# Cross-attention query projection: second panel computed with joined high and low activation parts, with its evacuation shared between ScalarE and VectorE

A Trainium2 kernel in raw Bass, reviewed for correctness before it was run.

## The reference

~~~python
import math
import jax, jax.numpy as jnp
from jax import lax
import numpy as np
D_MODEL = 2048
BATCH = 1
SEQ = 256
DEPTH = 1
MEM_LEN = 256
MEM_HEADS = 4
MEM_HEAD_DIM = D_MODEL // MEM_HEADS
BLOCK_Q = 128
SB_HEADS = 8
SB_HEAD_DIM = D_MODEL // 16
SB_WIDTH = SB_HEADS * SB_HEAD_DIM
DIFF_HEADS = 8
DIFF_V_DIM = D_MODEL // 16
DIFF_QK_DIM = DIFF_V_DIM // 2
DIFF_Q_WIDTH = DIFF_HEADS * 2 * DIFF_QK_DIM
DIFF_WIDTH = DIFF_HEADS * DIFF_V_DIM
MIX_WIDTH = SB_WIDTH + DIFF_WIDTH
IN_SPLITS = (SB_WIDTH, SB_WIDTH, SB_WIDTH, DIFF_Q_WIDTH, DIFF_Q_WIDTH, DIFF_WIDTH)
IN_WIDTH = sum(IN_SPLITS)
ROPE_DIM = DIFF_QK_DIM // 4
ROPE_THETA = 500000.0
PEER_HEADS = 8
N_KEYS = 128
N_EXPERTS = N_KEYS * N_KEYS
PEER_TOPK = 16
PEER_QUERY_DIM = 256
PEER_HALF = PEER_QUERY_DIM // 2
PEER_TOKEN_BLOCK = 128
LN_EPS = 1e-5
RMS_EPS = 1e-6
DEEPNORM_ALPHA = (2 * DEPTH) ** 0.25
DEEPNORM_BETA = (8 * DEPTH) ** -0.25
kernel_name = "hybrid_stickbreak_diffattn_peer_deepnorm"
def layer_norm(x, g, b):
    xf = x.astype(jnp.float32)
    mu = jnp.mean(xf, axis=-1, keepdims=True)
    var = jnp.mean(jnp.square(xf - mu), axis=-1, keepdims=True)
    return ((xf - mu) * lax.rsqrt(var + LN_EPS) * g.astype(jnp.float32)
            + b.astype(jnp.float32)).astype(x.dtype)
def rms_norm(x, g):
    xf = x.astype(jnp.float32)
    xf = xf * lax.rsqrt(jnp.mean(jnp.square(xf), axis=-1, keepdims=True) + RMS_EPS)
    return (xf * g.astype(jnp.float32)).astype(x.dtype)
def rope_partial(t, positions):
    half = ROPE_DIM // 2
    inv_freq = jnp.power(ROPE_THETA, -jnp.arange(half, dtype=jnp.float32) * 2.0 / ROPE_DIM)
    ang = positions.astype(jnp.float32)[:, None] * inv_freq[None, :]
    cos = jnp.cos(ang).astype(t.dtype)
    sin = jnp.sin(ang).astype(t.dtype)
    t1 = t[..., :half]
    t2 = t[..., half:ROPE_DIM]
    rest = t[..., ROPE_DIM:]
    return jnp.concatenate([t1 * cos - t2 * sin, t2 * cos + t1 * sin, rest], axis=-1)
def to_query_blocks(t):
    b, h, s, d = t.shape
    return t.reshape(b, h, s // BLOCK_Q, BLOCK_Q, d).transpose(2, 0, 1, 3, 4)
def from_query_blocks(o):
    nb, b, h, q, d = o.shape
    return o.transpose(1, 0, 3, 2, 4).reshape(b, nb * q, h, d)
def stick_breaking_attention(q, k, v):
    s_len, d = q.shape[2], q.shape[3]
    scale = 1.0 / math.sqrt(d)
    key_pos = jnp.arange(s_len)
    starts = jnp.arange(s_len // BLOCK_Q) * BLOCK_Q
    def block(args):
        qb, start = args
        z = jnp.einsum('bhqd,bhkd->bhqk', qb, k).astype(jnp.float32) * scale
        q_pos = start + jnp.arange(BLOCK_Q)
        before = key_pos[None, :] < q_pos[:, None]
        log_beta = jax.nn.log_sigmoid(z)
        log_keep = jnp.where(before, jax.nn.log_sigmoid(-z), 0.0)
        log_stick = lax.cumsum(log_keep, axis=3, reverse=True) - log_keep
        w = jnp.where(before, jnp.exp(log_beta + log_stick), 0.0)
        return jnp.einsum('bhqk,bhkd->bhqd', w.astype(v.dtype), v)
    return from_query_blocks(lax.map(block, (to_query_blocks(q), starts)))
def differential_attention(q1, k1, q2, k2, v, lam):
    s_len = q1.shape[2]
    scale = 1.0 / math.sqrt(DIFF_QK_DIM)
    key_pos = jnp.arange(s_len)
    starts = jnp.arange(s_len // BLOCK_Q) * BLOCK_Q
    def block(args):
        q1b, q2b, start = args
        q_pos = start + jnp.arange(BLOCK_Q)
        causal = key_pos[None, :] <= q_pos[:, None]
        s1 = jnp.einsum('bhqd,bhkd->bhqk', q1b, k1).astype(jnp.float32) * scale
        s2 = jnp.einsum('bhqd,bhkd->bhqk', q2b, k2).astype(jnp.float32) * scale
        p1 = jax.nn.softmax(jnp.where(causal, s1, -jnp.inf), axis=-1)
        p2 = jax.nn.softmax(jnp.where(causal, s2, -jnp.inf), axis=-1)
        w = p1 - lam * p2
        return jnp.einsum('bhqk,bhkd->bhqd', w.astype(v.dtype), v)
    out = lax.map(block, (to_query_blocks(q1), to_query_blocks(q2), starts))
    return from_query_blocks(out)
def hybrid_mixer(x, positions, w_in, sb_norm_gain, df_lambda, df_subln_gain, w_o, lambda_init):
    b, s, _ = x.shape
    proj = x @ w_in
    offsets = list(np.cumsum(IN_SPLITS)[:-1])
    sb_q, sb_k, sb_v, df_q, df_k, df_v = jnp.split(proj, offsets, axis=-1)
    def heads(t, h, d):
        return t.reshape(b, s, h, d).transpose(0, 2, 1, 3)
    sb_o = stick_breaking_attention(heads(sb_q, SB_HEADS, SB_HEAD_DIM),
                                    heads(sb_k, SB_HEADS, SB_HEAD_DIM),
                                    heads(sb_v, SB_HEADS, SB_HEAD_DIM))
    sb_o = rms_norm(sb_o, sb_norm_gain)
    dq = df_q.reshape(b, s, DIFF_HEADS, 2, DIFF_QK_DIM).transpose(3, 0, 2, 1, 4)
    dk = df_k.reshape(b, s, DIFF_HEADS, 2, DIFF_QK_DIM).transpose(3, 0, 2, 1, 4)
    q1, q2 = rope_partial(dq[0], positions), rope_partial(dq[1], positions)
    k1, k2 = rope_partial(dk[0], positions), rope_partial(dk[1], positions)
    lf = df_lambda.astype(jnp.float32)
    lam = (jnp.exp(jnp.sum(lf[0] * lf[1])) - jnp.exp(jnp.sum(lf[2] * lf[3]))
           + lambda_init)
    df_o = differential_attention(q1, k1, q2, k2, heads(df_v, DIFF_HEADS, DIFF_V_DIM), lam)
    df_o = rms_norm(df_o, df_subln_gain) * (1.0 - lambda_init)
    mixed = jnp.concatenate([sb_o.reshape(b, s, SB_WIDTH),
                             df_o.reshape(b, s, DIFF_WIDTH)], axis=-1)
    return mixed @ w_o
def memory_cross_attention(x, mem, w_mq, w_mkv, w_mo):
    b, s, _ = x.shape
    m = mem.shape[1]
    q = (x @ w_mq).reshape(b, s, MEM_HEADS, MEM_HEAD_DIM)
    kv = (mem @ w_mkv).reshape(b, m, 2, MEM_HEADS, MEM_HEAD_DIM)
    k, v = kv[:, :, 0], kv[:, :, 1]
    scores = jnp.einsum('bshd,bmhd->bhsm', q, k).astype(jnp.float32) / math.sqrt(MEM_HEAD_DIM)
    p = jax.nn.softmax(scores, axis=-1)
    o = jnp.einsum('bhsm,bmhd->bshd', p.astype(v.dtype), v).reshape(b, s, D_MODEL)
    return o @ w_mo
def peer_ffn(x, w_pq, sub_keys, expert_u, expert_v):
    b, s, d = x.shape
    q = (x @ w_pq).reshape(b, s, PEER_HEADS, 2, PEER_HALF)
    s1 = jnp.einsum('bshd,nd->bshn', q[..., 0, :], sub_keys[0]).astype(jnp.float32)
    s2 = jnp.einsum('bshd,nd->bshn', q[..., 1, :], sub_keys[1]).astype(jnp.float32)
    v1, i1 = lax.top_k(s1, PEER_TOPK)
    v2, i2 = lax.top_k(s2, PEER_TOPK)
    cand = (v1[..., :, None] + v2[..., None, :]).reshape(b, s, PEER_HEADS, PEER_TOPK * PEER_TOPK)
    cand_idx = (i1[..., :, None] * N_KEYS + i2[..., None, :]).reshape(
        b, s, PEER_HEADS, PEER_TOPK * PEER_TOPK)
    top, pos = lax.top_k(cand, PEER_TOPK)
    idx = jnp.take_along_axis(cand_idx, pos, axis=-1)
    g = jax.nn.softmax(top, axis=-1)
    n_blk = (b * s) // PEER_TOKEN_BLOCK
    xb = x.reshape(n_blk, PEER_TOKEN_BLOCK, d)
    ib = idx.reshape(n_blk, PEER_TOKEN_BLOCK, PEER_HEADS, PEER_TOPK)
    gb = g.reshape(n_blk, PEER_TOKEN_BLOCK, PEER_HEADS, PEER_TOPK)
    def block(args):
        xt, it, gt = args
        u = jnp.take(expert_u, it, axis=0)
        h = jnp.einsum('chkd,cd->chk', u, xt).astype(jnp.float32)
        a = gt * jax.nn.gelu(h, approximate=False)
        vv = jnp.take(expert_v, it, axis=0)
        return jnp.einsum('chk,chkd->cd', a.astype(x.dtype), vv)
    return lax.map(block, (xb, ib, gb)).reshape(b, s, d)
def setup_inputs(seed: int = 0) -> dict:
    key = jax.random.key(seed)
    ks = jax.random.split(key, 24)
    f32 = jnp.float32
    beta = DEEPNORM_BETA
    nrm = lambda k, shape: jax.random.normal(k, shape, dtype=f32)
    col_scale = jnp.concatenate([jnp.ones((2 * SB_WIDTH,), f32), beta * jnp.ones((SB_WIDTH,), f32),
                                 jnp.ones((2 * DIFF_Q_WIDTH,), f32), beta * jnp.ones((DIFF_WIDTH,), f32)])
    mkv_scale = jnp.concatenate([jnp.ones((D_MODEL,), f32), beta * jnp.ones((D_MODEL,), f32)])
    return {
        "x": nrm(ks[0], (BATCH, SEQ, D_MODEL)),
        "mem": nrm(ks[1], (BATCH, MEM_LEN, D_MODEL)),
        "w_in": nrm(ks[2], (DEPTH, D_MODEL, IN_WIDTH)) * (D_MODEL ** -0.5) * col_scale,
        "sb_norm_gain": 1.0 + 0.02 * nrm(ks[3], (DEPTH, SB_HEADS, SB_HEAD_DIM)),
        "df_lambda": 0.1 * nrm(ks[4], (DEPTH, 4, DIFF_QK_DIM)),
        "df_subln_gain": 1.0 + 0.02 * nrm(ks[5], (DEPTH, DIFF_V_DIM)),
        "w_o": nrm(ks[6], (DEPTH, MIX_WIDTH, D_MODEL)) * (MIX_WIDTH ** -0.5) * beta,
        "ln1_gain": 1.0 + 0.02 * nrm(ks[7], (DEPTH, D_MODEL)),
        "ln1_bias": 0.02 * nrm(ks[8], (DEPTH, D_MODEL)),
        "w_mq": nrm(ks[9], (DEPTH, D_MODEL, D_MODEL)) * (D_MODEL ** -0.5),
        "w_mkv": nrm(ks[10], (DEPTH, D_MODEL, 2 * D_MODEL)) * (D_MODEL ** -0.5) * mkv_scale,
        "w_mo": nrm(ks[11], (DEPTH, D_MODEL, D_MODEL)) * (D_MODEL ** -0.5) * beta,
        "ln2_gain": 1.0 + 0.02 * nrm(ks[12], (DEPTH, D_MODEL)),
        "ln2_bias": 0.02 * nrm(ks[13], (DEPTH, D_MODEL)),
        "w_pq": nrm(ks[14], (DEPTH, D_MODEL, PEER_HEADS * PEER_QUERY_DIM)) * (D_MODEL ** -0.5),
        "peer_sub_keys": nrm(ks[15], (DEPTH, 2, N_KEYS, PEER_HALF)) * (PEER_HALF ** -0.5),
        "peer_u": nrm(ks[16], (DEPTH, N_EXPERTS, D_MODEL)) * (D_MODEL ** -0.5),
        "peer_v": nrm(ks[17], (DEPTH, N_EXPERTS, D_MODEL)) * beta,
        "ln3_gain": 1.0 + 0.02 * nrm(ks[18], (DEPTH, D_MODEL)),
        "ln3_bias": 0.02 * nrm(ks[19], (DEPTH, D_MODEL)),
    }
def reference(x, mem, w_in, sb_norm_gain, df_lambda, df_subln_gain, w_o, ln1_gain, ln1_bias,
              w_mq, w_mkv, w_mo, ln2_gain, ln2_bias, w_pq, peer_sub_keys, peer_u, peer_v,
              ln3_gain, ln3_bias):
    positions = jnp.arange(x.shape[1])
    for l in range(DEPTH):
        lambda_init = 0.8 - 0.6 * math.exp(-0.3 * l)
        mix = hybrid_mixer(x, positions, w_in[l], sb_norm_gain[l], df_lambda[l],
                           df_subln_gain[l], w_o[l], lambda_init)
        x = layer_norm(DEEPNORM_ALPHA * x + mix, ln1_gain[l], ln1_bias[l])
        xa = memory_cross_attention(x, mem, w_mq[l], w_mkv[l], w_mo[l])
        x = layer_norm(DEEPNORM_ALPHA * x + xa, ln2_gain[l], ln2_bias[l])
        ff = peer_ffn(x, w_pq[l], peer_sub_keys[l], peer_u[l], peer_v[l])
        x = layer_norm(DEEPNORM_ALPHA * x + ff, ln3_gain[l], ln3_bias[l])
    return x
_drawn_inputs = setup_inputs
def setup_inputs(seed=0):
    import zlib
    import numpy as np
    out = dict(_drawn_inputs(seed))
    spreads = {}
    factors = {'df_lambda': 3.234,
     'ln3_gain': 23.036,
     'ln3_bias': 23.541,
     'df_subln_gain': 2.676,
     'sb_norm_gain': 2.927}
    for name, (base, spread) in spreads.items():
        noise = np.random.default_rng([zlib.crc32(name.encode()), seed]).standard_normal(out[name].shape)
        drawn = base * np.exp(spread * noise) if base else spread * noise
        out[name] = __import__('jax').numpy.asarray(drawn.astype(out[name].dtype))
    for name, factor in factors.items():
        out[name] = (out[name] * factor).astype(out[name].dtype)
    return out
~~~

## The kernel before

This version passed the check below.

Parts that the change does not touch are left out, as marked.

~~~python
import math
from collections import namedtuple
from contextlib import ExitStack
import concourse.bass as bass
from concourse import mybir
F32 = mybir.dt.float32
F32R = mybir.dt.float32r
U32 = mybir.dt.uint32
ALU = mybir.AluOpType
ACT = mybir.ActivationFunctionType
AX_X = mybir.AxisListType.X
P = 128
BANK = 512
NEG_BIG = -1.0e30
NEG_MAX = -3.0e38
ROPE_THETA = 500000.0
LAMBDA_INIT = 0.8 - 0.6 * math.exp(-0.3 * 0)
LN_EPS, RMS_EPS = 1e-5, 1e-6
ALPHA = 2.0 ** 0.25
class Steps:
    def __init__(self, eng, sem):
        self.eng, self.sem, self.base, self.n = eng, sem, 0, 0
# ... lines 23 to 33 left out
def layer_program(nc, x, mem, w_in, sb_gain, df_lambda, df_gain, w_o, ln1_g, ln1_b, w_mq, w_mkv,
                  w_mo, ln2_g, ln2_b, w_pq, sub_keys, peer_u, peer_v, ln3_g, ln3_b, rope, out):
    D = x.shape[2]
    NT = x.shape[1] // P
    T = NT * P
    KB = D // P
    SK = 2
    NS = KB // SK
    NP = D // BANK
    SBH, DH = sb_gain.shape[1], sb_gain.shape[2]
    SBW = SBH * DH
    QD = df_lambda.shape[2]
    ROT = rope.shape[1] // 2
    PH = w_pq.shape[2] // (2 * P)
    NKEY = sub_keys.shape[2]
    TOPK = 16
    MH = 4
    MB = KB // MH
    SB_SCALE, DF_SCALE, M_SCALE = DH ** -0.5, QD ** -0.5, (D // MH) ** -0.5
# ... lines 53 to 56 left out
    gates_dram = nc.dram_tensor("gates_scratch", (P * P * T,), F32, kind="Internal").ap()
    x2_dram = nc.dram_tensor("x2_scratch", (P, NT * D), F32, kind="Internal").ap()
    picked_dram = nc.dram_tensor("x2_picked_scratch", (16, D), F32, kind="Internal").ap()
    gates_by_one = gates_dram.rearrange("(e one) -> e one", one=1)
    gates_by_expert = gates_dram.rearrange("(e t) -> e t", t=T)
    with ExitStack() as ctx:
        def sb(name, cols, dt=F32):
            return ctx.enter_context(nc.sbuf_tensor(name, [P, cols], dt))
        def sem(name):
            return ctx.enter_context(nc.semaphore(name))
        RC = NT * D
        RAW, SPLIT = 8, 4
        SC = SK * BANK
        base = -(-nc.sbuf_base // 32) * 32
        TEMPS = 5632
        MASKS = 3 * P + T
        arena = sb("arena", 7 * RC + (RAW + 2 * SPLIT) * SC + TEMPS + MASKS + SBW)
        def at(name, col, cols, dt=F32):
            return nc.alloc_sbuf_tensor_at(name, [P, cols], dt, offset=base + 4 * col)
        RING = (RAW + 2 * SPLIT) * SC
        HOME = {n: RING + s * RC for s, n in enumerate((2, 4, 6, 0, 1, 3, 5))}
        TA = RING + 7 * RC
        r0, r1, r2, r3, r4, r5, r6 = [at(f"region{n}", HOME[n], RC) for n in range(7)]
        p1, p3 = [at(f"parts{n}", HOME[n], RC, F32R) for n in (1, 3)]
        p4_to_0 = at("parts4_to_0", HOME[4], HOME[0] + RC - HOME[4], F32R)[:, :]
        p4, p0 = p4_to_0[:, 0:RC], p4_to_0[:, 2 * RC:3 * RC]
        ring = at("weight_ring", 0, RING)
        ta = at("temps", TA, TEMPS)
        ta_parts = at("temp_parts", TA, TEMPS, F32R)
        sbg = at("sb_gains", TA + TEMPS, SBW)
        masks = at("masks", TA + TEMPS + SBW, MASKS)
        before, neg_after, neg_ones = [masks[:, n * P:(n + 1) * P] for n in range(3)]
        causal = masks[:, 3 * P:3 * P + T]
        split_ring = at("split_ring", RAW * SC, 2 * SPLIT * SC, F32R)
        def blocks(r):
            return r[:, :].rearrange("p (k t) -> p k t", k=KB)
        def rows(r):
            return r[:, :].rearrange("p (t n) -> p t n", t=NT)
        def parts(hi, lo):
            return [[r[:, k * T:(k + 1) * T] for k in range(KB)] for r in (hi, lo)]
        def mixed_rest(k):
            kind, b, hh = k // SBH, k % SBH // 2, k % 2
            c = kind * D + hh * SBW + b * T
            return p3[:, c:c + T]
        xT = memT = parts(p0, p4)
        x_lo_hi = p4_to_0.rearrange("p (m n) -> p m n", m=3)[:, 0:3:2, :]
        mixedT = [parts(p1, p3)[0], [mixed_rest(k) for k in range(KB)]]
        x1T = coT = x2T = parts(p1, p3)
        mixed_lo = p3[:, :].rearrange("p (m h n) -> p m h n", m=2, h=2)
        cqT = blocks(r0)
        def qk_tiles(n):
            return r1[:, n * 4 * T:(n + 1) * 4 * T].rearrange("p (b t) -> p b t", b=4)
        sb_v, df_v = rows(r2)[:, :, 0:SBW], rows(r2)[:, :, SBW:D]
        z1 = x1 = rows(r2)
        df_qk = rows(r3)
        gain_bias = [[r[:, n * D:(n + 1) * D] for n in range(2)] for r in (ta, r4)]
        x_in, mkT, x2 = rows(r5), blocks(r5), rows(r5)
        mem_in, mem_turned = r6[:, :], r5[:, :]
        mv, key_scores = rows(r6), rows(r6)
        def slots(r, n, first=0):
            return [r[:, (first + s) * SC:(first + s + 1) * SC] for s in range(n)]
        raw, w_hi, w_lo = slots(ring, RAW), slots(split_ring, SPLIT), slots(split_ring, SPLIT, SPLIT)
        UW = KB // 2 * P
        US = 3
        UNITS = 2 * NKEY
        SEARCHES = NT * PH
        EARLY = 3
        SPREAD = SEARCHES - EARLY
        PER = 18
        PICKED = 16
        GROUPED = P // PICKED
        ET = T - PICKED
        LINES = 2 * P * PICKED // P
        LINE_FROM, SUM_FROM, LINE_STEP = 26, 132, 3
        DOTS_AT, WEIGH_AT = 122, 130
        TURN_AT, RESIDUAL_AT = 174, 245
# ... lines 133 to 136 left out
        E = at("experts", 0, NKEY * ET)
        HALF = D // 2
        HALVES, FREE_V, HELD_V = 2 * NKEY, 2 * NKEY - 4, 4
        PASS_PAIRS, PAIRS = NKEY // 2, NKEY
        PAIR, OUT_T = 2 * ET, T
# ... lines 142 to 183 left out
        HR = ROT // 2
        k_st = ta[:, 0:512]
        df_st = ta[:, 512:1536].rearrange("p (t q c) -> p t q c", t=NT, q=2)
        ZC = 3 * P
# ... lines 188 to 216 left out
        dss, drs = small[:, 17:21], small[:, 21:25]
        mx, nmx, dsum, rsum, c2 = [small[:, 25 + 8 * n:33 + 8 * n] for n in range(5)]
        stats = small[:, 65:113].rearrange("p (t q c) -> p t q c", t=NT, c=6)
        row_sums, row_sum, neg_mean, square_sum = small[:, 65:69], small[:, 69:70], small[:, 70:71], small[:, 71:72]
        mvar = small[:, 113:117].rearrange("p (t c) -> p t c", t=NT)
        veps, rstd = small[:, 117:119], small[:, 119:121]
        ps = ctx.enter_context(nc.psum_tensor("ps", [P, 8, BANK], F32))
        def bank(b, n=1):
            return ps[:, b:b + n, :].rearrange("p b c -> p (b c)")
        x_landed = [sem(f"x_landed{q}") for q in range(NP)]
        mem_landed, small_landed = sem("mem_landed"), sem("small_landed")
        w_landed = [sem(f"w_landed{s}") for s in range(RAW)]
        hi_ready, lo_ready, w_used = sem("hi_ready"), sem("lo_ready"), sem("w_used")
        first_half_done = sem("first_half_done")
        pool_step, dve_step, act_step = sem("pool_step"), sem("dve_step"), sem("act_step")
        consts_ready = sem("consts_ready")
        turned, turned_hi, turned_taken = sem("turned"), sem("turned_hi"), sem("turned_taken")
        proj_taken = sem("proj_taken")
        qk_copied = sem("qk_copied")
        roped = sem("roped")
        k_staged, df_staged = sem("k_staged"), sem("df_staged")
        z_ready, dfT_ready, dfT_copied = sem("z_ready"), sem("dfT_ready"), sem("dfT_copied")
        e_ready, sp_ready = sem("e_ready"), sem("sp_ready")
        s_ready, stick_ready = sem("s_ready"), sem("stick_ready")
        smax_ready, p_ready, wexp_in, wexp_out = sem("smax_ready"), sem("p_ready"), sem("wexp_in"), sem("wexp_out")
        w_ready, pw_ready = sem("w_ready"), sem("pw_ready")
        o_ready, pT_ready, pT_copied = sem("o_ready"), sem("pT_ready"), sem("pT_copied")
        ss_ready, ms_ready, rms_ready, o_normed = sem("ss_ready"), sem("ms_ready"), sem("rms_ready"), sem("o_normed")
        do_ready, oT_ready, oT_hi, oT_copied = sem("do_ready"), sem("oT_ready"), sem("oT_hi"), sem("oT_copied")
        z_landed, gb_landed = sem("z_landed"), sem("gb_landed")
        var_ready, rstd_ready, x_ready = sem("var_ready"), sem("rstd_ready"), sem("x_ready")
        cs_ready, cmax_ready, cp_ready, cn_ready = sem("cs_ready"), sem("cmax_ready"), sem("cp_ready"), sem("cn_ready")
        cT_ready, cT_copied = sem("cT_ready"), sem("cT_copied")
        co_ready, co_hi, co_copied = sem("co_ready"), sem("co_hi"), sem("co_copied")
        keys_landed, keysT_ready, keysT_copied = sem("keys_landed"), sem("keysT_ready"), sem("keysT_copied")
        ks_ready, ks_copied = sem("ks_ready"), sem("ks_copied")
        spilled, x2_spilled, x2_landed = sem("spilled"), sem("x2_spilled"), sem("x2_landed")
# ... lines 254 to 273 left out
        PS = 2 * NS
        IN_PAIRS = w_in.shape[2] // (2 * BANK)
        MKV0 = IN_PAIRS
        MEM_PANELS = w_mkv.shape[2] // BANK - 1
        WO_AT = 2 * MKV0 + MEM_PANELS
        MV_AT = WO_AT + NP
# ... lines 280 to 282 left out
        BODIES = SBH // 2
        CREDIT = 2
        CHUNKS = ((0, 4, 8, 11, 13, 14), (14, 16, 20, 24, 26, 26), (26, 28, 32, 36, 39, 40), (40, 44, 48, 52, 55, 56))
        HELD = 3
        QUARTERED = [2 * MKV0 <= at < WO_AT or at == MV_AT or at >= 2 * PQ0 for at in range(2 * PQ0 + NP)]
        LANDED = [sum(64 if four else 16 for four in QUARTERED[:at + 1]) for at in range(2 * PQ0 + NP)]
        block = ctx.enter_context(nc.Block())
        @block.sync
        def _(sp):
            def load_x(qs):
                for q in qs:
                    cols = slice(q * BANK, (q + 1) * BANK)
                    sp.dma_start(x_in[:, :, cols], x_rows[:, :, cols]).then_inc(x_landed[q], 16)
            def load_pair(w, i, pair, first=False):
                for j in range(PS):
                    if not (first and j < RAW):
                        sp.wait_ge(lo_ready, pair * PS + (j + 1 - RAW))
                    cols = w[0][:, bass.ds(i * 2 * BANK + (j // NS) * BANK, BANK)]
                    src = cols.rearrange("(s k p) n -> s p k n", s=NS, p=P)[j % NS]
# ... lines 302 to 305 left out
            def load_panel(w, q, at):
                for j in range(NS):
                    sp.wait_ge(lo_ready, at * NS + (j + 1 - RAW))
                    src = w[0][:, q * BANK:(q + 1) * BANK].rearrange("(s k p) n -> s p k n", s=NS, p=P)[j]
                    sp.dma_start(raw[j].rearrange("p (k n) -> p k n", k=SK), src).then_inc(w_landed[j], 16)
            def load_panel_by_quarters(w, cols, at):
                rows_of = w[0].rearrange("(q k s) n -> q s k n", q=4, k=KB)
                for j in range(NS):
                    sp.wait_ge(lo_ready, at * NS + (j + 1 - RAW))
                    for q in range(4):
                        dst = raw[j][32 * q:32 * q + 32, :].rearrange("p (k n) -> p k n", k=SK)
                        sp.dma_start(dst, rows_of[q][:, SK * j:SK * j + SK, cols]).then_inc(w_landed[j], 16)
            load_x([0])
            load_pair(w_in, 0, 0, first=True)
# ... lines 320 to 329 left out
            for w, first_pair in ((w_mq, MQ0), (w_mo, MO0)):
                with sp.Fori(0, w.shape[2] // (2 * BANK)) as i:
                    load_pair(w, i, i + first_pair)
            def load_query_weights(pair, js):
                rows_of = w_pq[0].rearrange("(m q k s) n -> m q s k n", m=2, q=4, k=KB // 2)
                for j in js:
                    sp.wait_ge(lo_ready, (PQ0 + pair) * PS + (j + 1 - RAW))
                    m, k = j % NS // 4, SK * (j % 4)
                    cols = slice((2 * pair + j // NS) * BANK, (2 * pair + j // NS + 1) * BANK)
                    for q in range(4):
                        dst = raw[j % RAW][32 * q:32 * q + 32, :].rearrange("p (k n) -> p k n", k=SK)
                        sp.dma_start(dst, rows_of[m][q][:, k:k + SK, cols]).then_inc(w_landed[j % RAW], 16)
            load_query_weights(0, range(12))
            sp.wait_ge(x_ready, 16)
# ... lines 344 to 412 left out
        def _(pe):
            def turn(src, group, nth):
# ... lines 415 to 420 left out
                m.then_inc(turned, 1)
            def part_products(kind, w, parts_of, nth, b0, opens=False, closes=False):
                for k in range(SK):
                    kk = nth * SK + k
# ... lines 425 to 435 left out
                return m
            def slices(kind, js, pair, acts, par, spare):
                b0 = 2 * par
                for j in js:
                    if j % NS == 0:
                        pe.wait_ge(proj_taken, pair * 2 + j // NS + CREDIT - spare)
                    pe.wait_ge(hi_ready, pair * PS + j + 1)
                    part_products(kind, w_hi[j % SPLIT], acts, j % NS, b0, opens=True)
                    pe.wait_ge(lo_ready, pair * PS + j + 1)
                    m = part_products(kind, w_lo[j % SPLIT], acts[:1], j % NS, b0, closes=True)
                    m.then_inc(w_used, 1)
            def joined_slices(js, pair, b0):
                for j in js:
                    if j % NS == 0:
                        pe.wait_ge(proj_taken, pair * 2 + j // NS + CREDIT - 1)
                    pe.wait_ge(hi_ready, pair * PS + j + 1)
                    for k in range(SK):
                        kk = j % NS * SK + k
                        for nb in range(4):
                            nc.tensor.matmul(ps[:, b0 + nb, :].rearrange("p (m t) -> p m t", m=2),
                                             w_hi[j % SPLIT][:, k * BANK + nb * P:k * BANK + (nb + 1) * P],
                                             x_lo_hi[:, :, kk * T:(kk + 1) * T], start=kk == 0, stop=False,
                                             skip_group_check=True)
                    pe.wait_ge(lo_ready, pair * PS + j + 1)
                    for k in range(SK):
                        kk = j % NS * SK + k
                        for nb in range(4):
                            m = nc.tensor.matmul(ps[:, b0 + nb, T:2 * T],
                                                 w_lo[j % SPLIT][:, k * BANK + nb * P:k * BANK + (nb + 1) * P],
                                                 xT[0][kk], start=False, stop=kk == KB - 1, skip_group_check=True)
                    m.then_inc(w_used, 1)
            def one_panel(kind, at, acts, par):
                slices(kind, range(at % 2 * NS, at % 2 * NS + NS), at // 2, acts, par, 1)
            def last_panel(at, acts, par, apart):
                b0 = 2 * par
                pair, end = at // 2, at % 2 * NS + NS
                ends = range(end - apart, end)
                slices("rows", range(end - NS, end - apart), pair, acts, par, 1)
                for t in range(NT):
                    for j in ends:
                        if t == 0:
                            pe.wait_ge(lo_ready, pair * PS + j + 1)
                        hi, lo = w_hi[j % SPLIT], w_lo[j % SPLIT]
                        for k in range(SK):
                            kk = j % NS * SK + k
                            a_hi, a_lo = acts[0][kk], acts[1][kk]
                            for n, (a, w) in enumerate(((a_hi, hi), (a_hi, lo), (a_lo, hi))):
                                m = nc.tensor.matmul(ps[:, b0 + t, :], a[:, t * P:(t + 1) * P],
                                                     w[:, k * BANK:(k + 1) * BANK], start=False,
                                                     stop=kk == KB - 1 and n == 2)
                        if t == NT - 1:
                            m.then_inc(w_used, 1)
                    if t == 0:
                        m.then_inc(first_half_done, 1)
            def panel(kind, s, pair, acts, flip=0):
                slices(kind, range(s * NS, (s + 1) * NS), pair, acts, s ^ flip, 1)
            def section(kind, first_pair, pairs, acts, flip=0):
# ... lines 493 to 524 left out
            def attention_body(b, chunks):
                pe.wait_ge(k_staged, b + 1)
                pe.wait_ge(oT_copied, b * 2 - 1 + CREDIT)
                pe.wait_ge(proj_taken, 2 * MKV0 - 1 + CREDIT)
                for hh in range(2):
                    q0 = (b * 2 + hh) * T
# ... lines 531 to 534 left out
                pe.wait_ge(df_staged, b + 1)
                pe.wait_ge(pT_copied, b * 2 + CREDIT)
                pe.wait_ge(turned_taken, 14)
                for hh in range(2):
# ... lines 539 to 545 left out
                pe.wait_ge(dfT_copied, b * 2 + 2)
                pe.wait_ge(o_normed, b * 2 + CREDIT)
                pe.wait_ge(oT_copied, b * 2 + CREDIT)
                for hh in range(2):
                    for first in range(2):
# ... lines 551 to 559 left out
                for hh in range(2):
# ... lines 561 to 563 left out
                    nc.tensor.matmul(ps[:, 2 + hh, P:T], neg_ones[:, :], sp_z[hh][:, T:ZC], start=False, stop=True,
                                     skip_group_check=True).then_inc(stick_ready, 1)
                memory_slices(chunks[1], chunks[2])
                for hh in range(2):
# ... lines 568 to 582 left out
                for hh in range(2):
                    pe.wait_ge(pT_copied, b * 2 + hh + 1 + CREDIT)
                    v0 = (b * 2 + hh) * DH + SBW
                    nc.tensor.matmul(ps[:, 6, hh * T:hh * T + P], pT[hh][:, 0:P], r2[:, bass.ds(v0, DH)],
# ... lines 587 to 591 left out
                m.then_inc(do_ready, 1)
                pe.wait_ge(o_normed, b * 2 + 1 + CREDIT)
                for c in range(4):
                    m = nc.tensor.transpose(ps[:, 2, c * P:(c + 1) * P], sb_n[:, c, :], ident[:, :])
                m.then_inc(oT_ready, 1)
                memory_slices(chunks[3], chunks[4])
                pe.wait_ge(o_normed, b * 2 + 2 + CREDIT)
                for c in range(4):
                    m = nc.tensor.transpose(ps[:, 7, c * P:(c + 1) * P], df_n[:, c, :], ident[:, :])
                m.then_inc(oT_ready, 1)
                memory_slices(chunks[4], chunks[5])
            for b in range(BODIES):
                attention_body(b, CHUNKS[b])
            pe.wait_ge(oT_copied, 2 * BODIES + CREDIT)
            for q in range(NP - 1):
                one_panel("rows", WO_AT + q, mixedT, (q + 1) % 2)
# ... lines 608 to 613 left out
            def turn_norm(src, nth, done, pair, acts, lead, turned_before=0):
# ... lines 615 to 617 left out
                for g in range(turned_before, lead):
                    turn_group(g)
                for g in range(8):
                    if g == 0:
                        pe.wait_ge(proj_taken, pair * 2 - 1 + CREDIT)
                    pe.wait_ge(turned_hi, nth + g + 1)
                    pe.wait_ge(hi_ready, pair * PS + g + 1)
                    part_products("cols", w_hi[g % SPLIT], acts[:1], g, 0, opens=True)
                    if lead == 1 and g < 7:
                        turn_group(g + 1)
                    pe.wait_ge(lo_ready, pair * PS + g + 1)
                    part_products("cols", w_lo[g % SPLIT], acts[:1], g, 0)
                    pe.wait_ge(turned_taken, nth + g + 1)
                    m = part_products("cols", w_hi[g % SPLIT], acts[1:], g, 0, closes=True)
                    m.then_inc(w_used, 1)
                    if lead == 2 and g + 2 < 8:
                        turn_group(g + 2)
            turn_norm(x1, 16, 0, MQ0, x1T, lead=2, turned_before=2)
            panel("cols", 1, MQ0, x1T)
            section("cols", MQ0 + 1, NP // 2 - 1, x1T)
            def cross_scores(h):
                pe.wait_ge(proj_taken, 2 * MO0 - int(h < MH - 1) + CREDIT)
                for t in range(NT):
                    for kb in range(MB):
                        m = nc.tensor.matmul(ps[:, 4 + h, t * T:(t + 1) * T], cqT[:, h * MB + kb, t * P:(t + 1) * P],
                                             mkT[:, h * MB + kb, :], start=kb == 0, stop=kb == MB - 1)
                m.then_inc(cs_ready, 1)
            def turn_shares(h):
                pe.wait_ge(cn_ready, h + 1)
                if h == 0:
                    pe.wait_ge(proj_taken, 2 * MO0 - 1 + CREDIT)
                for m_t in range(NT):
                    for t in range(NT):
                        m = nc.tensor.transpose(ps[:, h, m_t * T + t * P:m_t * T + (t + 1) * P],
                                                c_p[:, h, t, m_t * P:(m_t + 1) * P], ident[:, :])
                m.then_inc(cT_ready, 1)
            def cross_values(g):
# ... lines 655 to 691 left out
            def key_products(pair, s):
                pe.wait_ge(proj_taken, pair * 2 + s + 1 + CREDIT)
                pe.wait_ge(ks_copied, pair * 2 + s - 2 * PQ0 + CREDIT - 1)
                for t in range(NT):
                    for n in range(4):
# ... lines 697 to 738 left out
            for i in range(NKEY - (NKEY - done) % 3, NKEY):
                split_block(i, i % 3)
            def hi_tile(slot, e, b, tile, start=False):
                return nc.tensor.matmul(ps[:, tile, 0:PAIR], v_hi[slot][:, tile * P:(tile + 1) * P],
                                        e_pair[e][:, b * PAIR:(b + 1) * PAIR], start=start, stop=False,
# ... lines 744 to 838 left out
        def _(act):
# ... lines 840 to 901 left out
            for pair in range(2):
# ... lines 903 to 905 left out
                for s in range(2):
                    split_hi(pair, range(4 + 8 * s if pair + s else 8, 11 + 8 * s))
                    act.wait_ge(w_used, pair * PS + (s + 1) * NS)
                    nc.scalar.activation(qk_tiles(2 * pair + s), ps[:, 4 * s:4 * s + 4, 0:T], ACT.Copy).then_inc(qk_copied, 1)
                    split_hi(pair, [11 + 8 * s])
            section("rows", sb_v, 2, 1)
# ... lines 912 to 931 left out
            def attention_body(b, chunks):
                for hh in range(2):
                    act.wait_ge(dfT_ready, b * 2 + hh + 1)
                    nc.scalar.activation(dfT[hh], ps[:, 4 + hh, :], ACT.Copy).then_inc(dfT_copied, 1)
                middle = (chunks[0] + chunks[1]) // 2
                for hh in range(2):
# ... lines 938 to 963 left out
                for hh in range(2):
                    act.wait_ge(pT_ready, b * 2 + hh + 1)
                    nc.scalar.activation(pT[hh], ps[:, 4 + hh, 0:ZC], ACT.Copy).then_inc(pT_copied, 1)
                memory_ahead(chunks[2], chunks[3])
                act.wait_ge(do_ready, b + 1)
# ... lines 969 to 972 left out
                act.wait_ge(oT_ready, b * 2 + 1)
                nc.scalar.activation(p1[:, bass.ds(b * 2 * T, 2 * T)], ps[:, 2, :], ACT.Copy).then_inc(oT_hi, 1)
                memory_ahead(chunks[3], chunks[4])
                act.wait_ge(oT_ready, b * 2 + 2)
                nc.scalar.activation(p1[:, bass.ds(b * 2 * T + SBH * T, 2 * T)], ps[:, 7, :],
                                     ACT.Copy).then_inc(oT_hi, 1)
                memory_ahead(chunks[4], chunks[5])
            act.preload_act_table_set("natural_log_exp_and_others")
            for b in range(BODIES):
                attention_body(b, CHUNKS[b])
            for at in range(WO_AT, MV_AT):
                split_hi(at // 2, range(at % 2 * NS + 4, at % 2 * NS + NS + 4))
            split_hi(MV_AT // 2, range(MV_AT % 2 * NS + 4, MV_AT % 2 * NS + 10))
            copy_turned(p1, 16, [0])
            split_hi(MQ0, [2])
            copy_turned(p1, 16, [1])
            act.wait_ge(proj_taken, MV_AT + CREDIT)
            take("rows", mv, (NP - 1) * BANK, MV_AT // 2, MV_AT % 2, 2)
            split_hi(MQ0, [3])
            copy_turned_norm(16, MQ0, 2)
            for i in range(NP // 2):
                split_pair(i + MQ0, lambda s: take("cols", r0, (i * 2 + s) * 2 * BANK, i + MQ0, s, 2 * s),
                           first=4 if i else 8)
            def share_exps(h):
                act.wait_ge(cmax_ready, h + 1)
                for t in range(NT):
                    n = 2 * h + t
                    m = nc.scalar.activation(c_p[:, h, t, :], ps[:, 4 + h, t * T:(t + 1) * T], ACT.Exp,
                                             bias=nmx[:, n:n + 1], scale=M_SCALE, accum_out=dsum[:, n:n + 1])
                m.then_inc(cp_ready, 1)
            def copy_shares(h):
                act.wait_ge(cT_ready, h + 1)
                nc.scalar.activation(c_pT[:, h, :, :], ps[:, h, :].rearrange("p (m q) -> p m q", m=NT),
                                     ACT.Copy).then_inc(cT_copied, 1)
            for h in range(MH - 1):
                share_exps(h)
            copy_shares(0)
            share_exps(MH - 1)
            for h in range(1, MH):
                copy_shares(h)
            for g in range(KB // 2):
# ... lines 1014 to 1018 left out
            act.wait_ge(keysT_ready, 1)
            nc.scalar.activation(keysT[:, :], ps[:, 7, 0:2 * NKEY], ACT.Copy).then_inc(keysT_copied, 1)
            copy_turned_norm(24, PQ0)
            def copy_scores(n, tk, panels=NP):
                act.wait_ge(ks_copied, panels + CREDIT)
                nc.scalar.activation(tk.sc, r6[:, bass.ds(n * 2 * NKEY, 2 * NKEY)], ACT.Copy).then_inc(sc_ready, 1)
            def gate_exps(n, tk):
                act.wait_ge(top_ready, n + 1)
                nc.scalar.activation(tk.ntop, tk.top[:, 0:1], ACT.Copy, scale=-1.0).then_inc(ntop_ready, 1)
                act.wait_ge(ntop_ready, n + 1)
                nc.scalar.activation(tk.top, tk.top, ACT.Exp, bias=tk.ntop, accum_out=tk.gsum).then_inc(gexp_ready, 1)
            def gate_shares(n, tk):
                act.wait_ge(gexp_ready, n + 1)
                act.wait_ge(gsum_ready, n + 1)
                nc.scalar.activation(gate_all[:, bass.ds(n * TOPK, TOPK)], tk.top, ACT.Copy, scale=tk.gsum).then_inc(gate_ready, 1)
            def unit_hi(u, slot):
                act.wait_ge(u_turned, u + 1)
                nc.scalar.activation(u_hi[slot][:, :], u_t[slot][:, :], ACT.Copy).then_inc(u_hi_ready, 1)
            for i in range(NP // 2):
                def take_scores(s):
                    act.wait_ge(ks_ready, i * 2 + s + 1)
                    nc.scalar.activation(key_scores[:, :, bass.ds((i * 2 + s) * BANK, BANK)],
                                         ps[:, 4 + 2 * s:6 + 2 * s, :], ACT.Copy).then_inc(ks_copied, 1)
                def take_queries(s):
                    act.wait_ge(w_used, (PQ0 + i) * PS + (s + 1) * NS)
                    if s == 0:
                        act.wait_ge(ks_copied, i * 2 + CREDIT)
                    nc.scalar.activation(pq_st[s].rearrange("p b t -> p (b t)"), bank(2 * s, 2),
                                         ACT.Copy).then_inc(proj_taken, 1)
                if i == 0:
                    split_hi(PQ0, range(8, 11))
# ... lines 1050 to 1135 left out
            QUADS = PASS_PAIRS // 2
# ... lines 1137 to 1181 left out
        def _(pool):
# ... lines 1183 to 1202 left out
            ZW = 2048
# ... lines 1204 to 1336 left out
        def _(dve):
# ... lines 1338 to 1497 left out
            def residual(z, x_old, at):
                for q in range(NP if at == WO_AT else NP - 1):
# ... lines 1500 to 1503 left out
                    if q == NP - 1:
# ... lines 1505 to 1508 left out
                        steps.did(nc.vector.bn_stats(stats[:, 0, q, :], z[:, 0, cols]))
                        dve.wait_ge(w_used, pair * PS + (s + 1) * NS)
                        nc.vector.scalar_tensor_tensor(out=z[:, 1, cols], in0=x_old[:, 1, cols], scalar=ALPHA,
                                                       in1=ps[:, b0 + 1, :], op0=ALU.mult, op1=ALU.add).then_inc(proj_taken, 1)
                        split_lo(MV_AT // 2, [MV_AT % 2 * NS + 2])
                        dve.wait_ge(proj_taken, at + q + 1 + CREDIT)
                        steps.did(nc.vector.bn_stats(stats[:, 1, q, :], z[:, 1, cols]))
                        split_lo(MV_AT // 2, [MV_AT % 2 * NS + 3])
                        continue
                    dve.wait_ge(w_used, pair * PS + (s + 1) * NS)
                    for t in range(NT):
                        m = nc.vector.scalar_tensor_tensor(out=z[:, t, cols], in0=x_old[:, t, cols], scalar=ALPHA,
                                                           in1=ps[:, b0 + t, :], op0=ALU.mult, op1=ALU.add)
                        if t == NT - 1:
                            m.then_inc(proj_taken, 1)
                        else:
                            steps.did(m)
# ... lines 1526 to 1528 left out
                    for t in range(NT):
                        if t == NT - 1:
                            dve.wait_ge(proj_taken, at + q + 1 + CREDIT)
                        steps.did(nc.vector.bn_stats(stats[:, t, q, :], z[:, t, cols]))
            def pieces(a, g, nth):
# ... lines 1534 to 1576 left out
            def second_norm():
# ... lines 1578 to 1580 left out
                for t in range(NT):
                    if t == 0:
                        dve.wait_ge(first_half_done, 2)
                    else:
                        dve.wait_ge(w_used, (at + 1) * NS)
                    m = nc.vector.scalar_tensor_tensor(out=x1[:, t, cols], in0=x1[:, t, cols], scalar=ALPHA,
                                                       in1=ps[:, t, :], op0=ALU.mult, op1=ALU.add)
                    if t == 0:
                        chain(m)
                    else:
                        m.then_inc(proj_taken, 1)
                        dve.wait_ge(proj_taken, at + 1 + CREDIT)
                    chain(nc.vector.bn_stats(stats[:, t, NP - 1, :], x1[:, t, cols]))
                    chain(nc.vector.bn_aggr(mvar[:, t, :], stats[:, t].rearrange("p q c -> p (q c)")))
                    nc.vector.tensor_scalar(veps[:, t:t + 1], mvar[:, t, 1:2], LN_EPS, None, ALU.add).then_inc(var_ready, 1)
                    if t == 0:
                        dve.wait_ge(gb_landed, 32 + 16 + 128)
                    for g in range(2):
                        centred(x1, x2, 1, t, g)
                    dve.wait_ge(rstd_ready, 2 + t)
                    for g in range(2):
                        steps.wait(but=1 - g)
                        scaled_group(x2, 1, t, g)
                for g in range(8):
                    turned_lo((p1, p3), 24, [g])
                    if g < 7:
                        split_lo(PQ0, [g + 1])
                    if g < 6:
                        normalize(x1, x2, 1, g + 2)
            dve.wait_ge(z_landed, 16)
            residual(z1, z1, WO_AT)
            first_norm()
            split_lo(MQ0, range(8, 20))
            split_lo(MQ0 + 1, range(4, 20))
            def cross_max(h):
                dve.wait_ge(cs_ready, h + 1)
                chain(nc.vector.tensor_reduce(mx[:, 2 * h:2 * h + 2], ps[:, 4 + h, :].rearrange("p (t m) -> p t m", t=NT),
                                              AX_X, ALU.max))
                nc.vector.tensor_scalar(nmx[:, 2 * h:2 * h + 2], mx[:, 2 * h:2 * h + 2], -M_SCALE, None,
                                        ALU.mult).then_inc(cmax_ready, 1)
            def cross_shares(h):
                dve.wait_ge(cp_ready, h + 1)
                chain(nc.vector.reciprocal(rsum[:, 2 * h:2 * h + 2], dsum[:, 2 * h:2 * h + 2]))
                for t in range(NT):
                    m = nc.vector.tensor_scalar(c_p[:, h, t, :], c_p[:, h, t, :], rsum[:, 2 * h + t:2 * h + t + 1], None,
                                                ALU.mult)
                m.then_inc(cn_ready, 1)
            cross_max(0)
            for h in range(1, MH):
                cross_max(h)
                cross_shares(h - 1)
# ... lines 1632 to 1638 left out
            def turn_unit(u, slot, nth, held=True):
# ... lines 1640 to 1642 left out
                nc.vector.transpose(u_t[slot][:, :].rearrange("p (k c r) -> p c k r", k=KB // 2, c=4),
                                    u_raw[slot][:, :].rearrange("p (c k s) -> p c k s", c=4, k=KB // 2)).then_inc(u_turned, 1)
            def unit_lo(u, slot):
                dve.wait_ge(u_hi_ready, u + 1)
# ... lines 1647 to 1704 left out
            GROUPS = 13
# ... lines 1706 to 1915 left out
_INS = ["x", "mem", "w_in", "sb_norm_gain", "df_lambda", "df_subln_gain", "w_o", "ln1_gain", "ln1_bias",
# ... lines 1917 to 1925 left out
def kernel(**inputs):
# ... lines 1927 to 1933 left out
    args = [nc.dram_tensor(n, a.shape, mybir.dt.from_np(a.dtype), kind="ExternalInput").ap()
            for n, a in arrays.items()]
    out = nc.dram_tensor("out_dram", (1, tokens, width), F32, kind="ExternalOutput").ap()
# ... lines 1937 to 1939 left out
~~~

## The change

The second query panel of the first `w_mq` pair streams the high and low parts of `x1` as one 512-column moving operand. Each high weight block then needs one matmul where it needed two, and the panel fills PSUM banks 4 to 7. ScalarE copies the high half of each bank into head 1's place in `cqT`, and VectorE adds the low half from PSUM. VectorE's add then counts the panel as taken, so the rest of the `proj_taken` bookkeeping keeps its numbers.

~~~diff
--- before.py
+++ after.py
@@ -77,8 +77,9 @@
         HOME = {n: RING + s * RC for s, n in enumerate((2, 4, 6, 0, 1, 3, 5))}
         TA = RING + 7 * RC
         r0, r1, r2, r3, r4, r5, r6 = [at(f"region{n}", HOME[n], RC) for n in range(7)]
         p1, p3 = [at(f"parts{n}", HOME[n], RC, F32R) for n in (1, 3)]
+        p1_p3 = at("parts1_and_3", HOME[1], 2 * RC, F32R)
         p4_to_0 = at("parts4_to_0", HOME[4], HOME[0] + RC - HOME[4], F32R)[:, :]
         p4, p0 = p4_to_0[:, 0:RC], p4_to_0[:, 2 * RC:3 * RC]
         ring = at("weight_ring", 0, RING)
         ta = at("temps", TA, TEMPS)
@@ -101,10 +102,12 @@
         xT = memT = parts(p0, p4)
         x_lo_hi = p4_to_0.rearrange("p (m n) -> p m n", m=3)[:, 0:3:2, :]
         mixedT = [parts(p1, p3)[0], [mixed_rest(k) for k in range(KB)]]
         x1T = coT = x2T = parts(p1, p3)
+        x1_hi_lo = p1_p3[:, :].rearrange("p (m n) -> p m n", m=2)
         mixed_lo = p3[:, :].rearrange("p (m h n) -> p m h n", m=2, h=2)
         cqT = blocks(r0)
+        second_queries = cqT[:, 4:8, :]
         def qk_tiles(n):
             return r1[:, n * 4 * T:(n + 1) * 4 * T].rearrange("p (b t) -> p b t", b=4)
         sb_v, df_v = rows(r2)[:, :, 0:SBW], rows(r2)[:, :, SBW:D]
         z1 = x1 = rows(r2)
@@ -231,9 +234,9 @@
         pool_step, dve_step, act_step = sem("pool_step"), sem("dve_step"), sem("act_step")
         consts_ready = sem("consts_ready")
         turned, turned_hi, turned_taken = sem("turned"), sem("turned_hi"), sem("turned_taken")
         proj_taken = sem("proj_taken")
-        qk_copied = sem("qk_copied")
+        qk_copied, query_copied = sem("qk_copied"), sem("query_copied")
         roped = sem("roped")
         k_staged, df_staged = sem("k_staged"), sem("df_staged")
         z_ready, dfT_ready, dfT_copied = sem("z_ready"), sem("dfT_ready"), sem("dfT_copied")
         e_ready, sp_ready = sem("e_ready"), sem("sp_ready")
@@ -463,8 +466,28 @@
                             m = nc.tensor.matmul(ps[:, b0 + nb, T:2 * T],
                                                  w_lo[j % SPLIT][:, k * BANK + nb * P:k * BANK + (nb + 1) * P],
                                                  xT[0][kk], start=False, stop=kk == KB - 1, skip_group_check=True)
                     m.then_inc(w_used, 1)
+            def joined_queries(js, pair):
+                for j in js:
+                    if j % NS == 0:
+                        pe.wait_ge(proj_taken, pair * 2 + j // NS + CREDIT - 1)
+                    pe.wait_ge(hi_ready, pair * PS + j + 1)
+                    for k in range(SK):
+                        kk = j % NS * SK + k
+                        for nb in range(4):
+                            nc.tensor.matmul(ps[:, 4 + nb, :].rearrange("p (m t) -> p m t", m=2),
+                                             w_hi[j % SPLIT][:, k * BANK + nb * P:k * BANK + (nb + 1) * P],
+                                             x1_hi_lo[:, :, kk * T:(kk + 1) * T], start=kk == 0, stop=False,
+                                             skip_group_check=True)
+                    pe.wait_ge(lo_ready, pair * PS + j + 1)
+                    for k in range(SK):
+                        kk = j % NS * SK + k
+                        for nb in range(4):
+                            m = nc.tensor.matmul(ps[:, 4 + nb, 0:T],
+                                                 w_lo[j % SPLIT][:, k * BANK + nb * P:k * BANK + (nb + 1) * P],
+                                                 x1T[0][kk], start=False, stop=kk == KB - 1, skip_group_check=True)
+                    m.then_inc(w_used, 1)
             def one_panel(kind, at, acts, par):
                 slices(kind, range(at % 2 * NS, at % 2 * NS + NS), at // 2, acts, par, 1)
             def last_panel(at, acts, par, apart):
                 b0 = 2 * par
@@ -632,9 +655,9 @@
                     m.then_inc(w_used, 1)
                     if lead == 2 and g + 2 < 8:
                         turn_group(g + 2)
             turn_norm(x1, 16, 0, MQ0, x1T, lead=2, turned_before=2)
-            panel("cols", 1, MQ0, x1T)
+            joined_queries(range(NS, PS), MQ0)
             section("cols", MQ0 + 1, NP // 2 - 1, x1T)
             def cross_scores(h):
                 pe.wait_ge(proj_taken, 2 * MO0 - int(h < MH - 1) + CREDIT)
                 for t in range(NT):
@@ -989,11 +1012,18 @@
             act.wait_ge(proj_taken, MV_AT + CREDIT)
             take("rows", mv, (NP - 1) * BANK, MV_AT // 2, MV_AT % 2, 2)
             split_hi(MQ0, [3])
             copy_turned_norm(16, MQ0, 2)
+            def take_queries(i, s):
+                if (i, s) == (0, 1):
+                    act.wait_ge(w_used, (MQ0 + 1) * PS)
+                    nc.scalar.activation(second_queries, ps[:, 4:8, 0:T], ACT.Copy).then_inc(query_copied, 1)
+                    return
+                if i == 1:
+                    act.wait_ge(proj_taken, 2 * MQ0 + 2 + CREDIT)
+                take("cols", r0, (i * 2 + s) * 2 * BANK, i + MQ0, s, 2 * s)
             for i in range(NP // 2):
-                split_pair(i + MQ0, lambda s: take("cols", r0, (i * 2 + s) * 2 * BANK, i + MQ0, s, 2 * s),
-                           first=4 if i else 8)
+                split_pair(i + MQ0, lambda s: take_queries(i, s), first=4 if i else 8)
             def share_exps(h):
                 act.wait_ge(cmax_ready, h + 1)
                 for t in range(NT):
                     n = 2 * h + t
@@ -1609,9 +1639,12 @@
                         normalize(x1, x2, 1, g + 2)
             dve.wait_ge(z_landed, 16)
             residual(z1, z1, WO_AT)
             first_norm()
-            split_lo(MQ0, range(8, 20))
+            split_lo(MQ0, range(8, 19))
+            dve.wait_ge(query_copied, 1)
+            nc.vector.tensor_tensor(second_queries, second_queries, ps[:, 4:8, T:2 * T], ALU.add).then_inc(proj_taken, 1)
+            split_lo(MQ0, [19])
             split_lo(MQ0 + 1, range(4, 20))
             def cross_max(h):
                 dve.wait_ge(cs_ready, h + 1)
                 chain(nc.vector.tensor_reduce(mx[:, 2 * h:2 * h + 2], ps[:, 4 + h, :].rearrange("p (t m) -> p t m", t=NT),
~~~

## The check

The check is the build for the chip, then a run in the instruction-level simulator with its race detector on. The run must end, and the outputs must be finite and agree with the reference within bounds. The ways it can end:

A. it passes
B. a data race: two accesses to the same memory (SBUF, PSUM or DRAM) that nothing orders, a PSUM bank conflict among them
C. a semaphore race: a wait that different increments can meet, or an increment or clear that is not ordered with a wait and can change what the wait sees
D. deadlock or hang: instructions wait on each other for ever, whether the build finds the cycle, the simulator stops, or the run times out
E. NaN or inf turns up in an output or on the way
F. wrong values: finite, but they differ from the reference by more than the check allows
G. a read of memory that was never written or still holds another tile's data, or an access out of bounds
H. the build refuses the kernel: no space, an operand or instruction that the hardware rules do not allow, or a check of the builder such as low-precision accumulation
I. the chip stops the program with an error

## The review, before the run

The sizes are D=2048, T=256, KB=16, SK=2, NS=8 and PS=16. That gives `WO_AT`=19, `MV_AT`=23 and MQ0=12. The `CREDIT` of 2 in the waits is read as `proj_taken`'s starting value.

**Order of `proj_taken` increments (riskiest).** Two engines now raise this semaphore in turn.
- ScalarE takes panel 24 and brings it to 27. VectorE's add for panel 25 brings it to 28. ScalarE takes panel 26 and brings it to 29.
- 27 comes before 28 because VectorE waits on `query_copied`. ScalarE raises that in its in-order queue after taking panel 24.
- 28 comes before 29 because of `act.wait_ge(proj_taken, 2 * MQ0 + 2 + CREDIT)`, which is 28, ahead of both takes with i=1.
- PE's joined panel waits for 26, the first panel of pair 13 for 27, and the second for 28. Each value has one possible last increment.
- `cross_scores` waits for 29 or 30, which includes the add.

**Banks 4 to 7.** These banks are new for this panel.
- Earlier users include the attention bodies and possibly the x1 transposes. The attention results are drained through the `pT_copied`, `o_normed` and `oT_copied` waits.
- `turn_norm` waits for `turned_hi` and `turned_taken` up to `nth + 8`, so every transposed group has been read before `joined_queries` starts.
- ScalarE reads the banks after `w_used` reaches `(MQ0 + 1) * PS`, which covers all 16 slices.
- VectorE reads them only after `query_copied`, so the two readers never share a bank at once. The Trainium skill's PSUM page counts even two reads as a collision.
- PE then works in banks 0 to 3. It returns to bank 4 in `cross_scores`, after the add.

**Accumulation.** `start=kk == 0` covers all 512 columns of one bank, and each bank holds one block.
- The low-weight matmuls add only to columns 0:T with `start=False`, after those columns were written.
- The half at T:2T is complete without them. Both halves are fully written, so nothing unwritten is read.
- The passing `joined_slices` uses the same flags with `skip_group_check=True`.

**Operand layout.** `HOME[1]` is RING+4·RC and `HOME[3]` is RING+5·RC, so `p1_p3` covers exactly p1 then p3.
- `x1T = parts(p1, p3)` is high then low. The high product therefore lands at 0:T, where `x1T[0]` with `w_lo` also goes.
- The three products are hi·hi, hi·lo and lo·hi, as before.
- `joined_slices` has low first and uses T:2T. The new code swaps this consistently.

**Destination.** `cqT[:, 4:8, :]` is columns 1024 to 2047 of r0, the same place the old take used at `2 * BANK`. Bank 4+nb maps to block 4+nb.
- r0 held the high part of `memT`. PE's MV reads of it precede the `w_used` count that ScalarE waits for.
- VectorE's in-place add is ordered after ScalarE's write by `query_copied`. It has only one PSUM input.

**Deadlock.**
- VectorE finishes `split_lo` for slices 8 to 18 before it waits. PE needs low slices only to 15 to finish the joined panel.
- Slice 18 needs slot 2 free, which is `w_used` of slice 14. It also needs the high split of 18, which does not depend on the add.
- ScalarE's wait for 28 comes at its take of panel 26. Its high splits before that take may need low slice 19 and later ones, which VectorE produces straight after the add.
- The add itself waits only on an earlier ScalarE instruction, so no cycle forms. Slice 19 is still split exactly once.

**Python scope.** A later `def take_queries(s)` reuses the name in the ScalarE function. The earlier lambda is called inside `split_pair` before that definition runs.

**Build.** The moving operand is [128, 2, 256] F32R with a step of 4096 elements, and the output fills one bank. The skill's limit of 512 output columns is met. The new semaphore is one more from the 256 on the core, of which some are reserved.

**Least trusted place.** `p1_p3` is read as F32R but written only through the aliases `p1` and `p3`. A builder check that followed tensor names could object. The writers are F32R views of the same bytes, and the kernel already aliases its arena widely. The hidden body of `split_pair` is the second doubt, but either likely placement of its take works.

Chances: A 0.88, B 0.03, C 0.03, D 0.02, E 0.005, F 0.015, G 0.005, H 0.01, I 0.005.

Forecast: A.

## The result

The version read memory that it had not written, or went out of bounds.

~~~text
RuntimeError: Attempt to read data for sbuf tensor parts1_and_3_58 (id: 16) accessed memory that's potentially conflicting with
  - parts1_56 (line 75, 
~~~

## The repair

A later version passed the same check. Against the failing version:

~~~diff
--- before.py
+++ after.py
@@ -71,20 +71,20 @@
         TEMPS = 5632
         MASKS = 3 * P + T
         arena = sb("arena", 7 * RC + (RAW + 2 * SPLIT) * SC + TEMPS + MASKS + SBW)
         def at(name, col, cols, dt=F32):
             return nc.alloc_sbuf_tensor_at(name, [P, cols], dt, offset=base + 4 * col)
         RING = (RAW + 2 * SPLIT) * SC
         HOME = {n: RING + s * RC for s, n in enumerate((2, 4, 6, 0, 1, 3, 5))}
         TA = RING + 7 * RC
         r0, r1, r2, r3, r4, r5, r6 = [at(f"region{n}", HOME[n], RC) for n in range(7)]
-        p1, p3 = [at(f"parts{n}", HOME[n], RC, F32R) for n in (1, 3)]
         p1_p3 = at("parts1_and_3", HOME[1], 2 * RC, F32R)
+        p1, p3 = p1_p3[:, 0:RC], p1_p3[:, RC:2 * RC]
         p4_to_0 = at("parts4_to_0", HOME[4], HOME[0] + RC - HOME[4], F32R)[:, :]
         p4, p0 = p4_to_0[:, 0:RC], p4_to_0[:, 2 * RC:3 * RC]
         ring = at("weight_ring", 0, RING)
         ta = at("temps", TA, TEMPS)
         ta_parts = at("temp_parts", TA, TEMPS, F32R)
         sbg = at("sb_gains", TA + TEMPS, SBW)
         masks = at("masks", TA + TEMPS + SBW, MASKS)
         before, neg_after, neg_ones = [masks[:, n * P:(n + 1) * P] for n in range(3)]
         causal = masks[:, 3 * P:3 * P + T]
~~~

## Why

The fault is a third tensor that is allocated over bytes that two other tensors write, and is then read.

`p1, p3 = [at(f"parts{n}", HOME[n], RC, F32R) for n in (1, 3)]` makes two tensors. The change adds `p1_p3 = at("parts1_and_3", HOME[1], 2 * RC, F32R)`. Each `at` call goes to `nc.alloc_sbuf_tensor_at`, so `parts1_and_3` is a separate tensor and not a view of the other two.

The addresses agree. `HOME` lists the regions as 2, 4, 6, 0, 1, 3, 5, so `HOME[1]` is RING + 4·RC and `HOME[3]` is RING + 5·RC. `p1_p3` therefore covers exactly the bytes of `p1` followed by those of `p3`.

The order of events is this:

1. ScalarE fills the high parts through `p1`, as in `copy_turned(p1, 16, [0])`. The lines that fill the low half for this use are left out. The similar call for the next norm is `turned_lo((p1, p3), 24, [g])`, which also names the two separate tensors.
2. No printed line writes through `p1_p3`.
3. `joined_queries(range(NS, PS), MQ0)` starts with j = 8, so kk = 0. Its first matmul reads `x1_hi_lo[:, :, kk * T:(kk + 1) * T]`. That is columns 0 to 255 of `p1`'s bytes and the same columns of `p3`'s, under the name `parts1_and_3`.
4. The simulator finds that the read may conflict with another tensor on those bytes and stops. Its message says that a read of `parts1_and_3_58` "accessed memory that's potentially conflicting with" `parts1_56`.

Overlapping allocation alone is not refused. The earlier version passed with `region1` and `parts1` on the same bytes. It also passed a joined read, `x_lo_hi`. There the wide tensor `p4_to_0` was the allocation, and `p4, p0 = p4_to_0[:, 0:RC], p4_to_0[:, 2 * RC:3 * RC]` were slices of it. A write through `p4` or `p0` and the joined read thus share one tensor.

The repair gives p1 and p3 the same structure. It deletes the separate `parts1` and `parts3` allocations and adds `p1, p3 = p1_p3[:, 0:RC], p1_p3[:, RC:2 * RC]`. Writes through `p1` and `p3` now count as writes to `parts1_and_3`, which the joined read names. Every byte address stays as it was. The `p1_p3` line itself is unchanged in the repair.

The repair removes the mismatch the checker tracks, and it changes no address, no instruction order and no value. The joined matmuls, the `query_copied` semaphore, ScalarE's copy and VectorE's add are untouched. The repaired version passed with them in place, so none of them was at fault.

The message is cut off after its first conflicting tensor, so it does not show whether `parts3` was listed too. Nor does the printed part name the reading instruction. That it was a joined matmul, most likely the first, follows from the code, since `x1_hi_lo` has no other use in the diff.

## On a chip

Very probably only the checker objects, though the failing version was not run on a chip. The Trainium skill's SBUF page says an operand is one start address with steps and counts, so the tensor's name never reaches the hardware. The repair keeps the same addresses and the same hand-written semaphores, and in the simulator its outputs agree with the reference within the check's bounds.

## The review in hindsight

The review named the cause and chose another letter. It wrote that `p1_p3` "is read as F32R but written only through the aliases `p1` and `p3`" and that a check following tensor names "could object". It then dismissed this because "the kernel already aliases its arena widely", and gave G 0.005. It also expected a builder check rather than a refused read in the simulator.

The step that failed was treating all aliasing as one kind. As far as the printed lines show, the existing overlaps reuse bytes at different times, for instance `r1` for `qk_tiles` and `p1` later for the parts. The new tensor was different: it read data that other tensors had written, and nothing printed wrote through it.

The code held the contrast. `joined_slices`, which the review cited as the passing model, reads `x_lo_hi` from `p4_to_0`, and `p4` and `p0` are slices of that same allocation. Setting those declarations beside the new `p1_p3` line shows that only the old pair shares one tensor between writer and reader.

The rest of the review, on semaphore counts, banks, accumulation flags and layout, is consistent with the repaired version passing with those lines unchanged.

## What to carry to other kernels

When a change adds a wider or reshaped tensor over existing bytes, find the last writer of each byte it reads and check that both go through the same allocation. Equal addresses are not enough for this simulator: allocate the wide tensor once and take the narrow ones as slices of it. Overlapping allocations that pass elsewhere in a kernel may show no more than that reuse over time is accepted; they need not show that one tensor may read what another wrote.
